# A change to a kernel

A Trainium2 kernel in Tile for eight cores. Each change is traced through the code before it is run; then its result is given, and at the end why.

## The inputs

From the reference program:

~~~python
D_MODEL = 2048
BATCH = 1
SEQ = 256
DEPTH = 2
HEAD_DIM = 128
N_HEADS_TOTAL = D_MODEL // HEAD_DIM
N_HEADS_C = N_HEADS_TOTAL // 4
N_HEADS_A = (N_HEADS_TOTAL - N_HEADS_C) // 2
N_HEADS_B = N_HEADS_TOTAL - N_HEADS_C - N_HEADS_A
DIFF_QK_DIM = HEAD_DIM // 2
WIDTH_A = N_HEADS_A * HEAD_DIM
WIDTH_B = N_HEADS_B * HEAD_DIM
WIDTH_C = N_HEADS_C * HEAD_DIM
MIX_WIDTH = WIDTH_A + WIDTH_B + WIDTH_C
IN_COLS = 3 * WIDTH_A + 3 * WIDTH_B + 2 * WIDTH_C
DILATION_PATTERNS = ((128, 1), (512, 4), (2048, 16))
BLK = 128
CHUNK = 128
ROPE_THETA = 500000.0
ROPE_FRACTION = 4
FFN_DIM = 5632
CONV_WIDTH = 3
EPS = 1e-6
kernel_name = "hybrid_dilated_diff_sgu_convffn"
_first_inputs = setup_float32
_narrow_inputs = setup_float32
~~~

The reference program's inputs, by name, type and shape, before any split over the cores:

~~~text
x: bfloat16 [1, 256, 2048]
norm_mix: bfloat16 [2, 2048]
w_in: bfloat16 [2, 2048, 5632]
lambda_q1: bfloat16 [2, 64]
lambda_k1: bfloat16 [2, 64]
lambda_q2: bfloat16 [2, 64]
lambda_k2: bfloat16 [2, 64]
diff_subln: bfloat16 [2, 128]
sgu_ln_g: bfloat16 [2, 512]
sgu_ln_b: bfloat16 [2, 512]
sgu_w: bfloat16 [2, 4, 128, 128]
sgu_b: bfloat16 [2, 4, 128]
w_out: bfloat16 [2, 2048, 2048]
norm_ffn: bfloat16 [2, 2048]
w_up: bfloat16 [2, 2048, 11264]
conv_w: bfloat16 [2, 3, 11264]
conv_b: bfloat16 [2, 11264]
w_down: bfloat16 [2, 5632, 2048]
norm_final: bfloat16 [2048]
~~~

## The kernel

This version passes the check below. Parts that the changes do not touch are left out, as marked.

~~~python
import math
import numpy as np
import concourse.bass as bass
from concourse import mybir
ALU = mybir.AluOpType
AF = mybir.ActivationFunctionType
AX = mybir.AxisListType
BF = mybir.dt.bfloat16
F32 = mybir.dt.float32
P = 128
NC = 8
D = 2048
S = 256
KT = D // P
FSH = 704
UPW = 1472
FFN = 5632
EPS = 1e-6
NEG = -1e30
ALL = ("core_a", "core_b", "hbm")
def input_shard_spec():
    return {
        "w_out": (None, None, ALL),
        "w_down": (None, ALL, None),
        "norm_ffn": (None, ALL),
        "norm_final": (ALL,),
    }
def _tables():
    def rope(head_dim):
        rd = head_dim // 4
        inv = 1.0 / (500000.0 ** (np.arange(0, rd, 2, dtype=np.float64) / rd))
        ang = np.arange(S, dtype=np.float64)[:, None] * inv[None, :]
        return np.cos(ang).T, np.sin(ang).T
    cos = np.ones((2, P, S), np.float32)
    sin = np.zeros((2, P, S), np.float32)
    perm = np.zeros((2, P, P), np.float32)
    for kind, hd, starts in ((0, 128, (0,)), (1, 64, (0, 64))):
        c, s = rope(hd)
        n = c.shape[0]
        for st in starts:
# ... lines 41 to 73 left out
    mf = np.concatenate([mask[kinds], flags], axis=2)
    return trig.astype(np.float32), mf.astype(np.float32)
def kernel(tc, ins, outs):
    import ml_dtypes
    nc = tc.nc
    V, A, G, T, SY = nc.vector, nc.scalar, nc.gpsimd, nc.tensor, nc.sync
# ... lines 80 to 87 left out
    with (
        tc.tile_pool(name="wts", bufs=1) as wts,
        tc.tile_pool(name="cst", bufs=1) as cst,
        tc.tile_pool(name="net", bufs=1) as net,
        tc.tile_pool(name="act", bufs=2) as act,
        tc.tile_pool(name="pacc", bufs=3, space=bass.MemoryType.PSUM) as pacc,
        tc.tile_pool(name="psc", bufs=1, space=bass.MemoryType.PSUM) as psc,
        tc.tile_pool(name="pmi", bufs=3, space=bass.MemoryType.PSUM) as pmi,
    ):
        xtt = wts.tile([P, 2, D], BF, tag="wup", name="xtt")
        xt = [xtt[:, h] for h in range(2)]
        identt = cst.tile([P, P], BF, name="ident")
        A.dma_start(out=identt[:], in_=d_eye[:, :])
        ident = identt[:]
        g0r = cst.tile([16, P], BF, name="g0r")
        A.dma_start(out=g0r[:], in_=ins["norm_mix"][0].rearrange("(k p) -> k p", p=P))
        rows1 = cst.tile([32, P], BF, name="rows1")
        G.memset(rows1[:], 0.0)
        lamr = cst.tile([2, 4, 64], BF, name="lamr")
        for i, n in enumerate(("lambda_q1", "lambda_k1", "lambda_q2", "lambda_k2")):
            A.dma_start(out=lamr[:, i], in_=ins[n][:, :])
        A.dma_start(out=rows1[0:2, :], in_=ins["diff_subln"][:, :])
        ctab = cst.tile([P, 2 * S + 2 * P], BF, name="ctab")
        trig, tri = ctab, ctab[:, 2 * S + P : 2 * S + 2 * P]
        mflag = cst.tile([P, 3 * P + 8], F32, name="mflag")
        mask, flag = mflag[:, 0 : 3 * P], mflag[:, 3 * P :]
        xo = cst.tile([P, 2, 256], BF, name="xo")
        def load_x(h):
            for c in range(2):
                cs = slice(1024 * c, 1024 * c + 1024)
                SY.dma_start(out=xt[h][:, cs], in_=ins["x"][0, h * P : (h + 1) * P, cs])
        def load_ctab():
            SY.dma_start(out=ctab[:], in_=d_trig[bass.ds(ps_, 1)].rearrange("a p c -> (a p) c"))
        def load_mask():
            SY.dma_start(out=mflag[:], in_=d_mask[bass.ds(ps_, 1)].rearrange("a p c -> (a p) c"))
        def load_xo():
            SY.dma_start(out=xo[:], in_=ins["x"][0].rearrange("(h p) c -> p h c", p=P)[:, :, bass.ds(ps_ * 256, 256)])
# ... lines 125 to 136 left out
        def after(d, *others):
            for o in others:
                tc.add_manual_dep(
                    d.ins, o.ins.name,
                    mybir.DependencyInfo(mybir.DependencyClass.Sync, mybir.DependencyReason.DATA),
                    reason="bound the bulk loads in flight",
                )
        def pull(out, in_, gate=None):
            d = SY.dma_start(out=out, in_=in_)
            lag = inflight[0]
            if len(bulk) >= lag:
                after(d, bulk[-lag])
            if gate is not None:
                after(d, gate)
            bulk.append(d)
        def load_in(l, gate=None):
            for j, off in ((2, voff), (0, qoff), (1, koff)):
                t = wts.tile([P, KT, 256], BF, name=f"win{j}")
                src = ins["w_in"][l].rearrange("(k p) c -> p k c", p=P)
                for c in range(4):
                    pull(t[:, c * 4 : c * 4 + 4, :], src[:, c * 4 : c * 4 + 4, bass.ds(off, 256)], gate if j == 2 and c == 0 else None)
                w_in[l][j] = t
                if l == 0 and j == 2:
                    load_x(1)
                    load_ctab()
                if l == 0 and j == 0:
                    load_mask()
        def load_out(l):
            t = wts.tile([P, KT, 256], BF, name="wout")
            for c in range(4):
                pull(t[:, c * 4 : c * 4 + 4], ins["w_out"][l].rearrange("(k p) c -> p k c", p=P)[:, c * 4 : c * 4 + 4])
            w_out[l] = t
        def load_up(l, grp):
            if l == 0 and grp == 0:
                w_up[0] = w_up[1] = wts.tile([P, KT, UPW], BF, tag="wup", name="wup")
            t = w_up[l]
            src = ins["w_up"][l].rearrange("(k p) c -> p k c", p=P)
            lo, n = 384 * grp, (384, 320)[grp]
            ks = ([0, 2, 4, 6, 8, 10, 12, 14, 16], [0, 3, 6, 9, 12, 16])[grp]
            for k0, k1 in zip(ks, ks[1:]):
                for g in range(2):
                    pull(t[:, k0:k1, g * 768 + lo : g * 768 + lo + n], src[:, k0:k1, bass.ds(ps_ * FSH + g * FFN + lo, n)])
        def fold_up(l):
            t = w_up[l]
            for c in range(2):
                G.tensor_copy(out=t[:, 8 * c : 8 * c + 8, FSH : FSH + 64], in_=t[:, 8 * c : 8 * c + 8, UPW - 64 : UPW])
        wdn = wts.tile([P, 6, D], BF, name="wdn")
        def load_dn(l, gate=None):
            for c in range(2):
                cs = slice(1024 * c, 1024 * c + 1024)
                for k in range(5):
                    pull(wdn[:, k, cs], ins["w_down"][l][k * P : (k + 1) * P, cs], gate if k == 0 and c == 0 else None)
                pull(wdn[0:64, 5, cs], ins["w_down"][l][640:704, cs])
        load_in(0)
        CV = 0
        rows = cst.tile([P, P], BF, name="rows")
        sgw = cst.tile([P, 2, 2, P], BF, name="sgw")
        sgb = cst.tile([1, 2, 2, P], BF, name="sgb")
# ... lines 195 to 197 left out
        def load_sgw(l):
            SY.dma_start(out=sgw[:, l], in_=ins["sgu_w"][l][bass.ds(coff, 2)].rearrange("g i j -> i g j"))
        load_sgw(0)
        SY.dma_start(out=sgb[:], in_=ins["sgu_b"][:, bass.ds(coff, 2), :].unsqueeze(0))
        SY.dma_start(out=rows1[2:6, :], in_=ins["sgu_ln_g"][:, bass.ds(coff * 128, 256)].rearrange("l (m p) -> l m p", p=P))
        SY.dma_start(out=rows1[6:10, :], in_=ins["sgu_ln_b"][:, bass.ds(coff * 128, 256)].rearrange("l (m p) -> l m p", p=P))
        pg_ = G.partition_id()
        grow = cst.tile([P, 256], BF, name="grow")
        def load_rows():
            G.dma_start(out=grow[:], in_=ins["norm_final"][:].unsqueeze(0).broadcast_to([P, 256]))
            G.dma_start(out=rows[88:92, :], in_=ins["norm_ffn"].rearrange("l (m p) -> l m p", p=P))
            for g in range(2):
                o = pg_ * FSH + g * FFN
                G.dma_start(out=rows[CV + 40 * g : CV + 40 * g + 30, :], in_=ins["conv_w"][:, :, bass.ds(o, 640)].rearrange("l k (t p) -> (l k) t p", p=P))
                G.dma_start(out=rows[CV + 40 * g + 30 : CV + 40 * g + 40, :], in_=ins["conv_b"][:, bass.ds(o, 640)].rearrange("l (t p) -> l t p", p=P))
                G.dma_start(out=rows[CV + 80 : CV + 86, 64 * g : 64 * g + 64], in_=ins["conv_w"][:, :, bass.ds(o + 640, 64)].rearrange("l k p -> (l k) p"))
                G.dma_start(out=rows[CV + 86 : CV + 88, 64 * g : 64 * g + 64], in_=ins["conv_b"][:, bass.ds(o + 640, 64)])
            G.dma_start(out=rows[92:94, :], in_=ins["norm_mix"][1][bass.ds(pg_ * 256, 256)].rearrange("(m p) -> m p", p=P))
            G.dma_start(out=rows[94:96, :], in_=ins["norm_final"][:].rearrange("(m p) -> m p", p=P))
        def ccol(l, j, t):
            if t == 5:
                return CV + (80 + l * 3 + j if j < 3 else 86 + l)
            g, t = (0, t) if t < 5 else (1, t - 6)
            return CV + 40 * g + ((l * 3 + j) * 5 + t if j < 3 else 30 + l * 5 + t)
        load_xo()
        load_out(0)
        load_sgw(1)
        load_up(0, 0)
        inflight[0] = 3
        load_up(0, 1)
        ones = cst.tile([P, P], F32, name="ones")
        V.memset(ones[:], 1.0)
        onesb = cst.tile([P, P], BF, name="onesb")
        V.memset(onesb[:], 1.0)
        mhalf = cst.tile([P, 2], F32, name="mhalf")
        V.memset(mhalf[:], -0.5)
        ohalf = cst.tile([P, 2], F32, name="ohalf")
        epsq = cst.tile([1, 2], F32, name="epsq")
        V.memset(epsq[:], (P * EPS) ** 0.5)
        gxf = [net.tile([P, NC * 258], BF, name=f"gx0{h}") for h in range(2)]
        gxa = [t[:, 0 : NC * 256].rearrange("p (r a f) -> p r a f", r=NC, a=2) for t in gxf]
        gxb = [net.tile([P, NC, 2, P], BF, name=f"gx1{h}")[:] for h in range(2)]
        gx = [[gxa, gxb]] * 2
        sq = [[[net.tile([P, NC, 1], F32, name=f"sq{l}{j}{h}") for h in range(2)] for j in range(2)] for l in range(2)]
        fin = [t[:].rearrange("p (r f) -> p r f", r=NC) for t in gxf]
        mixall = [[net.tile([P, NC, 2, P], BF, name=f"mx{h}") for h in range(2)]] * 2
        stat = [[net.tile([P, NC, 2], F32, name=f"st{l}{h}") for h in range(2)] for l in range(2)]
        rso = mixall
        rsi = [[net.tile([P, 16, P], BF, name=f"rsi{h}") for h in range(2)]] * 2
        outsb = [t[:] for t in gxf] + gxb + [t[:] for a in sq for b in a for t in b]
        outsb += [t[:] for t in mixall[0]] + [t[:] for a in stat for t in a]
        with (
            tc.collective(replica_groups=[list(range(8))], shared_outs=outsb, sems=40) as cc,
            tc.manual_schedule(),
        ):
            nsem = [0]
            def gather(dst, src):
                s = cc.sems[nsem[0]]
                nsem[0] += 1
                pat = "R p f -> S p R f" if len(src.shape) == 2 else "R p a f -> S p R a f"
                inc = cc.remote_dma_broadcast_einops(dst, src, remote_sem=s, repeat=pat)
                cc.wait_inc(s, inc, acquire=[dst])
            def rscatter(dst, src):
                s = cc.sems[nsem[0]]
                nsem[0] += 1
                inc = cc.remote_dma_broadcast_einops(dst, src, remote_sem=s, rearrange="R p S f -> S p R f")
                cc.wait_inc(s, inc, acquire=[dst])
            g0 = cst.tile([P, 16], F32, name="g0")
            gx0 = [gx[0][0][h].rearrange("p r a f -> p (r a) f") for h in range(2)]
            xs = [cst.tile([P, 2, P], F32, name=f"xs{h}") for h in range(2)]
            ssq0 = [cst.tile([P, 1], F32, name=f"ssq0{h}") for h in range(2)]
            def start_x(h):
                A.activation(rsi[0][h][:].rearrange("p c f -> p (c f)"), xt[h], AF.Square, scale=D**-0.5, accum_out=ssq0[h][:])
                for c in range(4):
                    tp = pmi.tile([P, 4, P], BF, name="mi")
                    for i in range(4):
                        k = c * 4 + i
                        T.transpose(tp[:, i], xt[h][:, k * P : (k + 1) * P], ident)
                    V.tensor_tensor(out=gx0[h][:, c * 4 : c * 4 + 4], in0=tp[:], in1=g0[:, c * 4 : c * 4 + 4].unsqueeze(2).broadcast_to([P, 4, P]), op=ALU.mult)
            def own_x(h):
                if True:
                    tp = pmi.tile([P, 2, P], BF, name="mi")
                    for i in range(2):
                        T.transpose(tp[:, i], xo[:, h, i * P : (i + 1) * P], ident)
                    V.tensor_copy(out=xs[h][:], in_=tp[:])
            cols = cst.tile([P, P], F32, name="cols")
            cols1 = cst.tile([P, 32], F32, name="cols1")
            nlam = cst.tile([P, 2], F32, name="nlam")
            geff = cst.tile([P, 2], F32, name="geff")
            wmT = [cst.tile([P, 2, P], BF, name=f"wmT{l}") for l in range(2)]
            BT = [cst.tile([P, 2, P], F32, name=f"BT{l}") for l in range(2)]
            def setup_cols():
                cp = pmi.tile([P, P], BF, name="mi")
                T.transpose(cp[:], rows[:], ident)
                V.tensor_copy(out=cols[:], in_=cp[:])
                V.tensor_scalar(out=cols[:, CV + 40 : CV + 80], in0=cols[:, CV + 40 : CV + 80], scalar1=0.5, scalar2=None, op0=ALU.mult)
                V.tensor_scalar(out=cols[64:128, CV + 80 : CV + 88], in0=cols[64:128, CV + 80 : CV + 88], scalar1=0.5, scalar2=None, op0=ALU.mult)
            ls = cst.tile([2, 2], F32, name="ls")
            le = cst.tile([2, 2], F32, name="le")
            lam_dd = []
            def setup_lam1():
                lp = cst.tile([2, 2, 64], F32, name="lp")
                V.tensor_tensor(out=lp[:], in0=lamr[:, 0::2], in1=lamr[:, 1::2], op=ALU.mult)
                V.tensor_reduce(out=ls[:], in_=lp[:], axis=AX.X, op=ALU.add)
            def setup_geff():
                for l in range(2):
                    V.tensor_scalar(out=geff[:, l : l + 1], in0=cols1[:, l : 1 + l], scalar1=(1.0 - lam_init[l]) * P**0.5, scalar2=flag[:, 2:3], op0=ALU.mult, op1=ALU.mult)
                V.tensor_scalar(out=ohalf[:], in0=mhalf[:], scalar1=flag[:, 2:3], scalar2=None, op0=ALU.mult)
                V.tensor_scalar(out=geff[:], in0=geff[:], scalar1=flag[:, 3:4], scalar2=flag[:, 5:6], op0=ALU.add, op1=ALU.mult)
            def setup_lam2a():
                ld = cst.tile([2, 2], F32, name="ld")
                V.tensor_tensor(out=ld[:, 0:1], in0=le[:, 1:2], in1=le[:, 0:1], op=ALU.subtract)
                dd = cst.tile([2, 2], F32, name="dd")
                V.tensor_scalar(out=dd[:], in0=ident[0:2, 0:2], scalar1=ld[:, 0:1], scalar2=None, op0=ALU.mult)
                lam_dd.append(dd)
            def setup_lam2b():
                lq = pmi.tile([P, 2], F32, name="mi")
                T.matmul(lq[:], ones[0:2, :], lam_dd[0][:], start=True, stop=True)
                for l in range(2):
                    V.tensor_scalar(out=nlam[:, l : l + 1], in0=lq[:, l : l + 1], scalar1=-lam_init[l], scalar2=flag[:, 2:3], op0=ALU.add, op1=ALU.mult)
            def setup_rows1():
                cp = pmi.tile([P, 32], BF, name="mi")
                T.transpose(cp[:], rows1[:], ident[0:32, 0:32])
                V.tensor_copy(out=cols1[:], in_=cp[:])
            def setup_sgu1(l):
                wp_ = pmi.tile([P, 2, P], BF, name="mi")
                for s in range(2):
                    T.transpose(wp_[:, s], sgw[:, l, s], ident)
                V.tensor_tensor(out=wmT[l][:], in0=wp_[:], in1=tri.unsqueeze(1).broadcast_to([P, 2, P]), op=ALU.mult)
            def setup_sgu2(l):
                ra = pmi.tile([P, 2, 2, P], F32, name="mi")
                T.matmul(ra[:, 0], onesb[:], wmT[l][:], start=True, stop=True)
                T.matmul(ra[:, 1], onesb[0:1, :], sgb[:, l], start=True, stop=True)
                rb = cst.tile([P, 2, P], F32, name="rb")
                V.tensor_copy(out=rb[:], in_=ra[:, 1])
                for s in range(2):
                    V.scalar_tensor_tensor(out=BT[l][:, s], in0=ra[:, 0, s], scalar=cols1[:, 6 + 2 * l + s : 7 + 2 * l + s], in1=rb[:, s], op0=ALU.mult, op1=ALU.add)
            junk = cst.tile([P, 1], F32, name="junk")
            def spin(n, which=1):
                t = pacc.tile([P, 2, S], F32, name="acc") if which == 2 else psc.tile([P, 2, S], F32, name=f"sc{which}")
                for _ in range(n):
                    T.matmul(t[:, 0, 0:P], onesb[:], ident, start=True, stop=True)
            def warm(fn):
                A.activation(junk[:], ones[:, 0:1], fn)
            def rsqrt(out, x, eps):
                if eps is not None:
                    G.tensor_scalar(out=out, in0=x, scalar1=eps, scalar2=None, op0=ALU.add)
                    x = out
                return G.tensor_tensor(out=out, in0=x, in1=mhalf[:, 0 : x.shape[1]], op=ALU.pow)
            class Rstd:
                def __init__(m, t):
                    m.t = t
                def __getitem__(m, i):
                    return m.t[i]
            def rstd_of(ms, eps=EPS):
                r = act.tile([P, 1], F32, name="rr", bufs=4)
                made = rsqrt(r[:], ms, eps)
                r = Rstd(r)
                r.made = made
                return r
            def diag(r):
                dg = act.tile([P, P], F32, name="dg")
                V.tensor_scalar(out=dg[:], in0=ident, scalar1=r[:], scalar2=None, op0=ALU.mult)
                return dg
            def bcast(dg):
                pr = pmi.tile([P, P], F32, name="mi")
                T.matmul(pr[:], ones[:], dg[:], start=True, stop=True)
                R = act.tile([P, P], F32, name="R", bufs=4)
                V.tensor_copy(out=R[:], in_=pr[:])
                return R
            def rstd_from(sqt):
                tot = act.tile([P, 1], F32, name="tot")
                V.tensor_reduce(out=tot[:], in_=sqt.rearrange("p r o -> p o r"), axis=AX.X, op=ALU.add)
                return rstd_of(tot[:], None)
            kT = [cst.tile([P, 2, S], BF, name="kT")] * 2
            vS = [cst.tile([P, 2, 256], BF, name="vS")] * 2
            ub = [cst.tile([P, 11, S + 2], BF, name=f"ub{l}") for l in range(1)] * 2
            G.memset(ub[0][:, :, 0:2], 0.0)
            hb = [cst.tile([P, 6, P], BF, name=f"hb{h}") for h in range(2)]
            for h in range(2):
                G.memset(hb[h][64:128, 5], 0.0)
            def sumsq(x2):
                pq = pmi.tile([P, 1], F32, name="mi")
                for m in range(2):
                    T.matmul(pq[:], x2[:, m], onesb[:, 0:1], start=(m == 0), stop=(m == 1))
                return pq
            def scaled(h, gcol):
                g = act.tile([P, 2, P], F32, name="xsg")
                for m in range(2):
                    V.tensor_scalar(out=g[:, m], in0=xs[h][:, m], scalar1=cols[:, gcol + m : gcol + m + 1], scalar2=None, op0=ALU.mult)
                return g
            def send_x(h, acc, xsg, gcol, dst, dsq):
                g = act.tile([P, 2, P], BF, name="gxs")
                for m in range(2):
                    V.scalar_tensor_tensor(out=g[:, m], in0=acc[:, m], scalar=cols[:, gcol + m : gcol + m + 1], in1=xsg[:, m], op0=ALU.mult, op1=ALU.add)
                gather(dst, g[:])
                return h, acc, dsq
            def upd(q, pool=False):
                h, acc, dsq = q
                V.tensor_tensor(out=xs[h][:], in0=xs[h][:], in1=acc[:], op=ALU.add)
                x2 = act.tile([P, 2, P], BF, name="x2")
                if pool:
                    G.tensor_tensor(out=x2[:], in0=xs[h][:], in1=xs[h][:], op=ALU.mult)
                else:
                    A.activation(x2[:], xs[h][:], AF.Square)
                return x2, dsq
            def send_sq(x2, dsq):
                pq = sumsq(x2)
                sqs = act.tile([P, 1], F32, name="sqs")
                V.tensor_scalar(out=sqs[:], in0=pq[:], scalar1=1.0 / D, scalar2=EPS / NC, op0=ALU.mult, op1=ALU.add)
                gather(dsq[:], sqs[:])
            def xk(l, j, h, k):
                return gx[l][j][h][:, k // 2, k % 2]
            class Mixer:
                def __init__(m, l, h):
                    m.l, m.h, m.qk = l, h, {}
                    m.nk = (h + 1) * P
                    m.hs = slice(h * P, (h + 1) * P)
                def pre(m):
                    l, h = m.l, m.h
                    m.r = rstd_of(ssq0[h][:]) if l == 0 else rstd_from(sq[l][0][h][:])
                def pre1(m):
                    m.dgr = diag(m.r)
                def pre2(m):
                    h = m.h
                    m.R = bcast(m.dgr)
                    m.cr = act.tile([P, 2, P], BF, name="cr")
                    V.tensor_tensor(out=m.cr[:, 0], in0=trig[:, h * P : (h + 1) * P], in1=m.R[:], op=ALU.mult)
                    V.tensor_tensor(out=m.cr[:, 1], in0=trig[:, S + h * P : S + (h + 1) * P], in1=m.R[:], op=ALU.mult)
                def pv_(m, k0=0, k1=KT):
                    if k0 == 0:
                        m.vac = pacc.tile([P, 256], F32, name="acc")
                    for k in range(k0, k1):
                        T.matmul(m.vac[:], xk(m.l, 0, m.h, k), w_in[m.l][2][:, k, :], start=(k == 0), stop=(k == KT - 1))
                def ev(m):
                    m.gv = act.tile([P, 256], F32, name="gv")
                    st = act.tile([P, 2], F32, name="stl")
                    m.gate_v = A.activation(m.gv[:], m.vac[:], AF.Gelu, scale=m.r[:], accum_out=st[:, 0:1])
                    gj = act.tile([P, 256], BF, name="gj")
                    A.activation(gj[:], m.gv[:], AF.Square, scale=512.0**-0.5, accum_out=st[:, 1:2])
                    gather(stat[m.l][m.h][:], st[:])
                def vs(m, eng=None):
                    if eng is None:
                        A.activation(vS[m.l][:, m.h], m.vac[:], AF.Copy, scale=m.r[:])
                    else:
                        V.tensor_scalar(out=vS[m.l][:, m.h], in0=m.vac[:], scalar1=m.r[:], scalar2=None, op0=ALU.mult)
                def pq_(m, c0=0, c1=4, k0=0, k1=KT):
                    for c in range(c0, c1):
                        if c % 2 == 0 and k0 == 0:
                            m.qk[c // 2] = pacc.tile([P, 2, P], F32, name="acc")
                        for k in range(k0, k1):
                            T.matmul(m.qk[c // 2][:, c % 2], w_in[m.l][c // 2][:, k, (c % 2) * P : (c % 2 + 1) * P], xk(m.l, 0, m.h, k), start=(k == 0), stop=(k == KT - 1))
                def eu(m):
                    m.uR = act.tile([P, 2, P], BF, name="uR")
                    V.tensor_tensor(out=m.uR[:], in0=m.qk[0][:], in1=m.R[:].unsqueeze(1).broadcast_to([P, 2, P]), op=ALU.mult)
                def gelu_u(m):
                    m.gu = act.tile([P, 2, P], BF, name="gu")
                    A.activation(m.gu[:], m.uR[:], AF.Gelu, scale=flag[:, 4:5])
                def raw(m, part):
                    m.rw = m.__dict__.get("rw", {})
                    m.rw[part] = act.tile([P, 2, P], BF, name="raw", bufs=3)
                    m.gate = A.activation(m.rw[part][:], m.qk[part][:], AF.Copy)
                def rope(m, part):
                    m.rope_a(part)
                    m.rope_b(part)
                def rope_a(m, part):
                    l, raw = m.l, m.rw[part]
                    rot = pmi.tile([P, 2, P], F32, name="mi")
                    T.matmul(rot[:], trig[:, 2 * S : 2 * S + P], raw[:], start=True, stop=True)
                    t1 = act.tile([P, 2, P], BF, name="t1")
                    V.tensor_tensor(out=t1[:], in0=raw[:], in1=m.cr[:, 0:1].broadcast_to([P, 2, P]), op=ALU.mult)
                    t2 = act.tile([P, 2, P], BF, name="t2")
                    V.tensor_tensor(out=t2[:], in0=rot[:], in1=m.cr[:, 1:2].broadcast_to([P, 2, P]), op=ALU.mult)
                    m.t12 = t1, t2
                def rope_b(m, part):
                    l = m.l
                    t1, t2 = m.t12
                    if part == 1:
                        V.tensor_tensor(out=kT[l][:, :, m.hs], in0=t1[:], in1=t2[:], op=ALU.add)
                        return
                    qr = act.tile([P, 2, P], BF, name="qr")
                    V.tensor_tensor(out=qr[:], in0=t1[:], in1=t2[:], op=ALU.add)
                    m.qm = act.tile([P, 2, 2, P], BF, name="qm")
                    V.tensor_scalar(out=m.qm[:, 0], in0=qr[:], scalar1=flag[:, 0:1], scalar2=None, op0=ALU.mult)
                    V.tensor_scalar(out=m.qm[:, 1], in0=qr[:], scalar1=flag[:, 1:2], scalar2=None, op0=ALU.mult)
                def sc(m):
                    m.sc_mm()
                    m.sc_t(0)
                    m.sc_t(1)
                def sc_mm(m):
                    nk, l = m.nk, m.l
                    m.mx = act.tile([P, 4], F32, name="mx")
                    m.E = act.tile([P, 2, 2, S], BF, name="E", bufs=1)
                    m.sl = act.tile([P, 4], F32, name="sl")
                    m.dg = act.tile([P, 4, P], BF, name="pdg")
                    m.scs = []
                    for s in range(2):
                        sc = psc.tile([P, 2, S], F32, name=f"sc{s}")
# ... lines 496 to 498 left out
                def sc_t(m, s):
                    nk = m.nk
                    mk = mask[:, 0:P] if m.h == 0 else mask[:, P:]
                    sm = act.tile([P, 2, S], F32, name="sm")
                    for j in range(2):
                        i = 2 * s + j
                        V.tensor_tensor_reduce(
                            out=sm[:, j, 0:nk], in0=m.scs[s][:, j, 0:nk], in1=mk, scale=1.0, scalar=3.0e38,
                            op0=ALU.add, op1=ALU.min, accum_out=m.mx[:, i : i + 1],
                        )
                        A.activation(m.E[:, s, j, 0:nk], sm[:, j, 0:nk], AF.Exp, scale=-1.0, bias=m.mx[:, i : i + 1], accum_out=m.sl[:, i : i + 1])
                def tr(m):
                    m.tr_(0)
                    m.tr_(1)
                def tr_(m, s):
                    h, l = m.h, m.l
                    if s == 0:
                        m.rl = act.tile([P, 4], F32, name="rl")
                        m.tp = pmi.tile([P, 2, 2, P], F32, name="mi")
                        m.pT = act.tile([P, 2, 2, P], BF, name="pT")
                    rl, tp = m.rl, m.tp
                    V.reciprocal(out=rl[:, 2 * s : 2 * s + 2], in_=m.sl[:, 2 * s : 2 * s + 2])
                    if s == 0:
                        V.tensor_scalar(out=m.dg[:, 0], in0=ident, scalar1=rl[:, 0:1], scalar2=None, op0=ALU.mult)
                    else:
                        A.activation(m.dg[:, 2], ident, AF.Copy, scale=rl[:, 2:3])
                    V.tensor_scalar(out=m.dg[:, 2 * s + 1], in0=ident, scalar1=rl[:, 2 * s + 1 : 2 * s + 2], scalar2=nlam[:, l : l + 1], op0=ALU.mult, op1=ALU.mult)
                    for kb in range(h + 1):
                        for j in range(2):
                            T.matmul(tp[:, s, kb], m.E[:, s, j, kb * P : (kb + 1) * P], m.dg[:, 2 * s + j], start=(j == 0), stop=(j == 1))
                def tr2(m):
                    m.tr2_(0)
                    m.tr2_(1)
                def tr2_(m, s):
                    h, pT, tp = m.h, m.pT, m.tp
                    if s == 0 or h == 0:
                        V.tensor_copy(out=pT[:, s, 0 : h + 1], in_=tp[:, s, 0 : h + 1])
                    else:
                        A.activation(pT[:, s, 0 : h + 1], tp[:, s, 0 : h + 1], AF.Copy)
                def pv1(m, dve=False):
                    h, l = m.h, m.l
                    o = pmi.tile([P, 2, P + 1], F32, name="mi")
                    T.matmul(o[:, :, P : P + 1], ones[0:1, :], epsq[:].unsqueeze(2), start=True, stop=True)
                    for s in range(2):
                        for kb in range(h + 1):
                            T.matmul(o[:, s, 0:P], m.pT[:, s, kb], vS[l][:, kb, s * P : (s + 1) * P], start=(kb == 0), stop=(kb == h))
                    os_ = act.tile([P, 2], F32, name="os")
                    oj = act.tile([P, 2, P + 1], BF, name="oj")
                    for s in range(2):
                        if dve:
                            if s == 0:
                                oc = act.tile([P, 2, P + 1], F32, name="oc")
                                V.tensor_copy(out=oc[:], in_=o[:])
                                o = oc
                            V.tensor_tensor_reduce(
                                out=oj[:, s], in0=o[:, s], in1=o[:, s], scale=1.0, scalar=0.0,
                                op0=ALU.mult, op1=ALU.add, accum_out=os_[:, s : s + 1],
                            )
                        else:
                            A.activation(oj[:, s], o[:, s], AF.Square, accum_out=os_[:, s : s + 1])
                    orr = act.tile([P, 2], F32, name="orr")
                    G.tensor_tensor(out=orr[:], in0=os_[:], in1=ohalf[:], op=ALU.pow)
                    m.o, m.orr = o, orr
                def pv2(m):
                    o, orr = m.o, m.orr
                    m.on = act.tile([P, 2, P], BF, name="on")
                    V.tensor_scalar(out=m.on[:, 0], in0=o[:, 0, 0:P], scalar1=orr[:, 0:1], scalar2=None, op0=ALU.mult)
                    V.tensor_scalar(out=m.on[:, 1], in0=o[:, 1, 0:P], scalar1=orr[:, 1:2], scalar2=None, op0=ALU.mult)
                def ln1(m):
                    l, h = m.l, m.h
                    st = stat[l][h]
                    ms = act.tile([P, 6], F32, name="ms")
                    vr = act.tile([P, 1], F32, name="vr")
                    G.tensor_tensor(out=ms[:, 0:2], in0=st[:, 6], in1=st[:, 7], op=ALU.add)
                    G.tensor_scalar(out=ms[:, 2:3], in0=ms[:, 0:1], scalar1=-1.0 / 512, scalar2=None, op0=ALU.mult)
                    G.tensor_tensor(out=ms[:, 3:4], in0=ms[:, 2:3], in1=ms[:, 2:3], op=ALU.mult)
                    G.tensor_tensor(out=ms[:, 4:5], in0=ms[:, 1:2], in1=ms[:, 3:4], op=ALU.subtract)
                    G.tensor_scalar(out=ms[:, 5:6], in0=ms[:, 4:5], scalar1=0.0, scalar2=EPS, op0=ALU.max, op1=ALU.add)
                    G.tensor_tensor(out=vr[:], in0=ms[:, 5:6], in1=mhalf[:, 0:1], op=ALU.pow)
                    m.ms, m.vr = ms, vr
                def ln2(m):
                    ms, vr = m.ms, m.vr
                    m.vh = act.tile([P, 256], BF, name="vh")
                    V.tensor_scalar(out=m.vh[:], in0=m.gv[:], scalar1=ms[:, 2:3], scalar2=vr[:], op0=ALU.add, op1=ALU.mult)
                def y(m):
                    l = m.l
                    yp = pmi.tile([P, 2, P], F32, name="mi")
                    for s in range(2):
                        T.matmul(yp[:, s], m.vh[:, s * P : (s + 1) * P], wmT[l][:, s], start=True, stop=True)
                    m.yp = yp
                def yc_(m):
                    m.yc_a()
                    m.yc_b()
                def yc_a(m):
                    l, yp = m.l, m.yp
                    m.yc = act.tile([P, 2, P], F32, name="yc")
                    for s in range(2):
                        V.scalar_tensor_tensor(out=m.yc[:, s], in0=yp[:, s], scalar=cols1[:, 2 + 2 * l + s : 3 + 2 * l + s], in1=BT[l][:, s], op0=ALU.mult, op1=ALU.add)
                def yc_b(m):
                    V.tensor_tensor(out=m.yc[:], in0=m.yc[:], in1=m.gu[:], op=ALU.mult)
                def join(m):
                    m.join_t()
                    m.join_s()
                def join_t(m):
                    m.op_ = pmi.tile([P, 2, P], BF, name="mi")
                    for s in range(2):
                        T.transpose(m.op_[:, s], m.on[:, s], ident)
                def join_s(m):
                    op_ = m.op_
                    mx_ = act.tile([P, 2, P], BF, name="mix")
                    V.scalar_tensor_tensor(out=mx_[:], in0=op_[:], scalar=geff[:, m.l : m.l + 1], in1=m.yc[:], op0=ALU.mult, op1=ALU.add)
                    gather(mixall[m.l][m.h][:], mx_[:])
            def outproj(l, h):
                acc = pacc.tile([P, 2, P], F32, name="acc")
                for m in range(2):
                    for k in range(KT):
                        T.matmul(acc[:, m], w_out[l][:, k, m * P : (m + 1) * P], mixall[l][h][:, k // 2, k % 2], start=(k == 0), stop=(k == KT - 1))
                return acc
            def outsend(l, h, acc, xsg):
                return send_x(h, acc, xsg, 88 + 2 * l, gx[l][1][h], sq[l][1][h])
            PAIRS = [(0, 6), (1, 7), (2, 8), (3, 9), (4, 10), (5,)]
            class Ffn:
                def __init__(m, l, h):
                    m.l, m.h, m.acc, m.c, m.m1 = l, h, {}, {}, {}
                def pre(m):
                    m.r = rstd_from(sq[m.l][1][m.h][:])
                    m.gate0 = m.r.made
                def pre1(m):
                    m.dgr = diag(m.r)
                def pre2(m):
                    m.R = bcast(m.dgr)
                def mm(m, p, i0=0, i1=2):
                    l, h = m.l, m.h
                    if i0 == 0:
                        m.acc[p] = pacc.tile([P, 2, P], F32, name="acc")
                    acc = m.acc[p]
                    for i, t in list(enumerate(PAIRS[p]))[i0:i1]:
                        o = t * P if t < 6 else 768 + (t - 6) * P
                        for k in range(KT):
                            T.matmul(acc[:, i], w_up[l][:, k, o : o + P], xk(l, 1, h, k), start=(k == 0), stop=(k == KT - 1))
                def ev1(m, p):
# ... lines 640 to 642 left out
                    c = m.c[p] = act.tile([P, 3, P], BF, name="cc", bufs=3)
                    m1 = act.tile([P, 2, P], BF, name="m1")
# ... lines 645 to 651 left out
                def ev1b(m, p):
                    l, h = m.l, m.h
                    u, lo, pr, c, m1 = ub[l], h * P, PAIRS[p], m.c[p], m.m1[p]
                    n = len(pr)
                    for i, t in enumerate(pr):
                        w = lambda j: cols[:, ccol(l, j, t) : ccol(l, j, t) + 1]
                        V.scalar_tensor_tensor(out=c[:, i], in0=u[:, t, lo : lo + P], scalar=w(0), in1=c[:, i], op0=ALU.mult, op1=ALU.add)
                    V.tensor_tensor(out=c[:, 0:n], in0=c[:, 0:n], in1=m1[:, 0:n], op=ALU.add)
                    m.gate = A.activation(c[:, 2], c[:, 0], AF.Tanh, scale=0.5)
                def ev2(m, p):
                    h, c = m.h, m.c[p]
                    V.scalar_tensor_tensor(out=c[:, 2], in0=c[:, 2], scalar=1.0, in1=c[:, 0], op0=ALU.add, op1=ALU.mult)
                    if p < 5:
                        V.tensor_tensor(out=hb[h][:, p], in0=c[:, 2], in1=c[:, 1], op=ALU.mult)
                    else:
                        V.tensor_tensor(out=hb[h][0:64, 5], in0=c[0:64, 2], in1=c[64:128, 0], op=ALU.mult)
            def down(l, h, filler=None, filler2=None, filler0=None):
                accs = {}
                def mms(q, ks):
                    if q not in accs:
                        if q in (1, 2):
                            accs[q] = psc.tile([P, 2, S], F32, name=f"sc{q - 1}")[:].rearrange("p a (b f) -> p (a b) f", b=2)
                        else:
                            accs[q] = pacc.tile([P, 4, P], F32, name="acc")[:]
                            if q == 3:
                                accs[4] = pmi.tile([P, 2, P], F32, name="mi")[:]
# ... lines 678 to 684 left out
                def evac(q):
                    if q == 3:
                        V.tensor_copy(out=rsi[l][h][:, 12:14], in_=accs[q][:, 0:2])
                        A.activation(rsi[l][h][:, 14:16], accs[4], AF.Copy)
                    elif q % 2 == 0:
                        A.activation(rsi[l][h][:, q * 4 : q * 4 + 4], accs[q], AF.Copy)
                    else:
                        V.tensor_copy(out=rsi[l][h][:, q * 4 : q * 4 + 4], in_=accs[q])
# ... lines 693 to 708 left out
            def sum_send(l, h, xsg):
                sm = pacc.tile([P, 2, P], F32, name="acc")
                for r in range(NC):
                    T.matmul(sm[:].rearrange("p m f -> p (m f)"), ident, rso[l][h][:, r].rearrange("p m f -> p (m f)"), start=(r == 0), stop=(r == NC - 1))
                return send_x(h, sm, xsg, 92, gx[1][0][h], sq[1][0][h])
            identF = cst.tile([P, P], F32, name="identF")
            def fin_view(h, m):
                if h == 0:
                    return fin[0]
                lo, n = ((0, 128), (NC * 128, 130))[m]
                return gxf[1][:, lo : lo + NC * n].rearrange("p (r f) -> p r f", r=NC)
            def fin_xs(h, ms):
                sm = pacc.tile([P, len(ms), P], F32, name="acc")
                for i, m in enumerate(ms):
                    T.matmul(sm[:, i], xs[h][:, m], identF[:], start=(i == 0), stop=False)
                return sm
            fin_part = act.tile([P, 2], F32, name="fpart")
            def fin_send(h, ms, sm, last):
                n = len(ms)
                for r in range(NC):
                    for i, m in enumerate(ms):
                        blk = rso[1][h][:, r, m] if h == 0 else rso[1][h][:].rearrange("p r m f -> p (r m) f")[:, m * NC + r]
                        T.matmul(sm[:, i], blk, ident, start=False, stop=(r == NC - 1 and i == n - 1))
                smf = sm[:].rearrange("p m f -> p (m f)")
                fs = act.tile([P, 129], F32, name=f"fs{h}{ms[0]}", bufs=1)
                jk = act.tile([P, 2, P], BF, name="x2")
                part = fin_part[:, ms[0] : ms[0] + 1]
                A.activation(jk[:, 0:n].rearrange("p m f -> p (m f)"), smf, AF.Square, scale=D**-0.5, accum_out=part)
                V.tensor_tensor(out=fs[:, 0 : 64 * n].bitcast(BF), in0=smf, in1=grow[:, ms[0] * P : (ms[0] + n) * P], op=ALU.mult)
                done = None
                if last:
                    if n == 2:
                        V.tensor_scalar(out=fs[:, 64 * n : 64 * n + 1], in0=part, scalar1=EPS / NC, scalar2=None, op0=ALU.add)
                    else:
                        done = V.tensor_scalar(out=fs[:, 64 * n : 64 * n + 1], in0=part, scalar1=fin_part[:, 0:1], scalar2=EPS / NC, op0=ALU.add, op1=ALU.add)
                gather(fin_view(h, ms[0]).bitcast(F32), fs[:, 0 : 64 * n + (1 if last else 0)])
                return done
            def final_out(h, r=None, rate_only=False):
                last = fin_view(h, 1)
                n = last.shape[2]
                r = r or rstd_from(last.bitcast(F32)[:, :, n // 2 - 1 : n // 2])
                if rate_only:
                    return r
                flat = rsi[1][h][:].rearrange("p c f -> p (c f)")
                ob = flat.rearrange("p (r m f) -> p r m f", r=NC, m=2)
                if h == 0:
                    V.tensor_scalar(out=flat.rearrange("p (r f) -> p r f", r=NC), in0=fin[0][:, :, 0:256], scalar1=r[:], scalar2=None, op0=ALU.mult)
                    return flat
                for c in range(4):
                    rs = slice(2 * c, 2 * c + 2)
                    for m in range(2):
                        if c < 3:
                            V.tensor_scalar(out=ob[:, rs, m], in0=fin_view(1, m)[:, rs, 0:P], scalar1=r[:], scalar2=None, op0=ALU.mult)
                        else:
                            A.activation(ob[:, rs, m], fin_view(1, m)[:, rs, 0:P], AF.Copy, scale=r[:])
                    (SY if c < 3 else A).dma_start(out=out[0, h * P : (h + 1) * P, 512 * c : 512 * c + 512], in_=flat[:, 512 * c : 512 * c + 512])
            def down_last():
                h, l, accs = 1, 1, {}
                cts = [[0, 2, 4, 6], [8, 10, 12, 14], [1, 3, 5, 7], [9, 11, 13, 15]]
                def mms(q, ks):
                    if q not in accs:
                        if q in (1, 2):
                            accs[q] = psc.tile([P, 2, S], F32, name=f"sc{q - 1}")[:].rearrange("p a (b f) -> p (a b) f", b=2)
                        else:
                            accs[q] = pacc.tile([P, 4, P], F32, name="acc")[:]
                            if q == 3:
                                accs[4] = pmi.tile([P, 2, P], F32, name="mi")[:]
                    for i, ct in enumerate(cts[q]):
                        for k in ks:
                            T.matmul(
                                accs[4][:, i - 2] if q == 3 and i > 1 else accs[q][:, i], wdn[:, k, ct * P : (ct + 1) * P], hb[h][:, k],
                                start=(k == 0 and (i == 0 or (q == 3 and i == 2))), stop=(k == 5 and (i == 3 or (q == 3 and i == 1))),
                            )
                def half(m):
                    rscatter(
                        rso[1][h][:].rearrange("p r m f -> p (r m) f")[:, m * NC : m * NC + NC],
                        rsi[1][h][:, m * NC : m * NC + NC],
                    )
                for q in range(4):
                    mms(q, range(3))
                mms(0, (3, 4, 5))
                A.activation(rsi[l][h][:, 0:4], accs[0], AF.Copy)
                mms(1, (3, 4, 5))
                V.tensor_copy(out=rsi[l][h][:, 4:8], in_=accs[1])
                half(0)
                mms(2, (3, 4, 5))
                A.activation(rsi[l][h][:, 8:12], accs[2], AF.Copy)
                mms(3, (3, 4, 5))
                V.tensor_copy(out=rsi[l][h][:, 12:14], in_=accs[3][:, 0:2])
                A.activation(rsi[l][h][:, 14:16], accs[4], AF.Copy)
                half(1)
            a, b = Mixer(0, 0), Mixer(0, 1)
            for l in range(2):
                f0, f1 = Ffn(l, 0), Ffn(l, 1)
                if l == 0:
                    warm(AF.Gelu)
                    g0p = pmi.tile([P, 16], BF, name="mi")
                    T.transpose(g0p[:], g0r[:], ident[0:16, 0:16])
                    V.tensor_copy(out=g0[:], in_=g0p[:])
                    start_x(0)
                    a.pre()
                    setup_lam1()
                    a.pre1()
                    a.pv_()
                    start_x(1)
                    b.pre()
                    a.ev()
                    a.vs()
                    b.pre1()
                    b.pv_()
                    a.pre2()
                    b.ev()
                    b.vs()
                    load_rows()
                    a.pq_(0, 1)
                    b.pre2()
                    a.pq_(1, 2)
                    a.raw(0)
                    a.eu()
                    a.gelu_u()
                    b.pq_(0, 1)
                    a.rope(0)
                    b.pq_(1, 2)
                    b.raw(0)
                    b.eu()
                    b.gelu_u()
                    setup_rows1()
                    setup_sgu1(0)
                    A.activation(le[:], ls[:], AF.Exp)
                    a.pq_(2, 3)
                    setup_sgu2(0)
                    setup_geff()
                    a.ln1()
                    a.pq_(3, 4)
                    setup_lam2a()
                    a.raw(1)
                    a.rope(1)
                    b.pq_(2, 3)
                    a.sc()
                    setup_lam2b()
                    b.pq_(3, 4)
                    a.tr_(0)
                    spin(4)
                    a.tr_(1)
                    b.raw(1)
                    spin(3)
                    a.tr2_(0)
                    a.tr2_(1)
                    a.ln2()
                    b.rope_a(0)
                    a.pv1()
                    a.y()
                    a.yc_a()
                    setup_cols()
                    spin(13)
                    a.pv2()
                    a.yc_b()
                    a.join_t()
                    spin(4, 2)
                    a.join_s()
                    b.rope_b(0)
                    b.rope_a(1)
                    b.rope_b(1)
                    own_x(0)
                    x0 = scaled(0, 88)
                    spin(11, 2)
                    b.sc_mm()
                    b.sc_t(0)
                    b.sc_t(1)
                    G.memset(wdn[64:128, 5, :], 0.0)
                    spin(4, 2)
                    o0 = outproj(0, 0)
                    b.tr_(0)
                    warm(AF.Tanh)
                    q0 = outsend(0, 0, o0, x0)
                    b.tr_(1)
                    b.ln1()
                    b.tr2_(0)
                    b.tr2_(1)
                    spin(8)
                    q0 = upd(q0, True)
                    b.ln2()
                    b.pv1()
                    A.activation(identF[:], ident, AF.Copy)
                    b.y()
                    spin(4)
                    send_sq(*q0)
                    b.yc_a()
                    f0.mm(0, 0, 1)
                    b.pv2()
                    b.yc_b()
                    b.join_t()
                    own_x(1)
                    b.join_s()
                    setup_sgu1(1)
                    f0.mm(0, 1, 2)
                    f0.pre()
                    load_dn(l, gate=f0.gate0)
                    f0.pre1()
                    f0.mm(1, 0, 1)
                    f0.pre2()
                    f0.mm(1, 1, 2)
                    setup_sgu2(1)
                    f0.ev1(0)
                    f0.mm(2)
                    f0.ev1(1)
                    f0.ev1b(0)
                else:
                    b = Mixer(1, 1)
                    spin(4)
                    a.rope(1)
                    spin(8)
                    a.ln1()
                    a.sc()
                    b.pv_(0, 12)
                    a.tr_(0)
                    b.pv_(12, 16)
                    a.tr_(1)
                    b.pq_(0, 1, 0, 4)
                    a.tr2_(0)
                    a.tr2_(1)
                    a.ln2()
                    b.pre()
                    a.pv1()
                    a.y()
                    a.yc_a()
                    b.ev()
                    b.pq_(0, 1, 4, 16)
                    a.pv2()
                    a.yc_b()
                    b.pre1()
                    b.pq_(1, 2)
                    a.join()
                    b.raw(0)
                    b.pre2()
                    b.eu()
                    b.gelu_u()
                    b.pq_(2, 3)
                    b.rope(0)
                    b.pq_(3, 4)
                    b.raw(1)
                    warm(AF.Exp)
                    b.vs()
                    x0 = scaled(0, 90)
                    o0 = outproj(1, 0)
                    q0 = outsend(1, 0, o0, x0)
                    b.rope(1)
                    q0 = upd(q0, True)
                    b.ln1()
                    spin(6, 2)
                    b.sc_mm()
                    spin(6, 2)
                    b.sc_t(0)
                    send_sq(*q0)
                    b.sc_t(1)
                    f0.mm(0, 0, 1)
                    b.tr_(0)
                    f0.mm(0, 1, 2)
                    b.tr_(1)
                    b.tr2()
# ... lines 969 to 1022 left out
                def fill0():
                    f1.pre2()
                    f1.ev1(0)
                    f1.ev1(1)
                    f1.ev1b(0)
                    f1.ev1b(1)
                    f1.ev2(0)
# ... lines 1030 to 1058 left out
                if l == 0:
                    load_up(1, 1)
                    a = Mixer(1, 0)
                    def fill():
                        warm(AF.Gelu)
                        a.pv_(0, 4)
                    def fill2():
                        a.pre()
                        a.pre1()
# ... lines 1068 to 1072 left out
                    a.vs()
                    a.pq_(0, 1)
                    a.pq_(1, 2)
                    a.raw(0)
                    q1 = upd(sum_send(l, 1, x1))
                    a.eu()
                    a.gelu_u()
                    a.pq_(2, 3)
                    a.rope(0)
                    a.pq_(3, 4)
                    a.raw(1)
                    warm(AF.Exp)
                    send_sq(*q1)
                else:
# ... lines 1087 to 1095 left out
~~~

## The check

Each version is built for the chip and then run in the instruction-level simulator with its race detector on. The run must end, and the outputs must be finite and agree with the reference within bounds. A version can fail by a data race, a semaphore race, a deadlock, NaN or inf, wrong values, a read of memory that it has not written, or a refusal by the build. The simulator fills memory that was never written with NaN and refuses most reads of bytes that still belong to an earlier tile. Tile gives a tile its slot at its first write; tiles of one tag take their slots in the order in which the code first writes them, while other ready work may be reordered; a deadlock over slots is found when the kernel is built.

## Change 1, to the kernel above

~~~diff
--- before.py
+++ after.py
@@ -302,7 +302,6 @@
             def setup_geff():
                 for l in range(2):
                     V.tensor_scalar(out=geff[:, l : l + 1], in0=cols1[:, l : 1 + l], scalar1=(1.0 - lam_init[l]) * P**0.5, scalar2=flag[:, 2:3], op0=ALU.mult, op1=ALU.mult)
-                V.tensor_scalar(out=ohalf[:], in0=mhalf[:], scalar1=flag[:, 2:3], scalar2=None, op0=ALU.mult)
                 V.tensor_scalar(out=geff[:], in0=geff[:], scalar1=flag[:, 3:4], scalar2=flag[:, 5:6], op0=ALU.add, op1=ALU.mult)
             def setup_lam2a():
                 ld = cst.tile([2, 2], F32, name="ld")
@@ -319,17 +318,23 @@
                 cp = pmi.tile([P, 32], BF, name="mi")
                 T.transpose(cp[:], rows1[:], ident[0:32, 0:32])
                 V.tensor_copy(out=cols1[:], in_=cp[:])
+                V.tensor_scalar(out=ohalf[:], in0=mhalf[:], scalar1=flag[:, 2:3], scalar2=None, op0=ALU.mult)
             def setup_sgu1(l):
                 wp_ = pmi.tile([P, 2, P], BF, name="mi")
                 for s in range(2):
                     T.transpose(wp_[:, s], sgw[:, l, s], ident)
                 V.tensor_tensor(out=wmT[l][:], in0=wp_[:], in1=tri.unsqueeze(1).broadcast_to([P, 2, P]), op=ALU.mult)
             def setup_sgu2(l):
+                sgu2b(l, sgu2a(l))
+            def sgu2a(l):
                 ra = pmi.tile([P, 2, 2, P], F32, name="mi")
                 T.matmul(ra[:, 0], onesb[:], wmT[l][:], start=True, stop=True)
                 T.matmul(ra[:, 1], onesb[0:1, :], sgb[:, l], start=True, stop=True)
                 rb = cst.tile([P, 2, P], F32, name="rb")
                 V.tensor_copy(out=rb[:], in_=ra[:, 1])
+                return ra, rb
+            def sgu2b(l, rab):
+                ra, rb = rab
                 for s in range(2):
                     V.scalar_tensor_tensor(out=BT[l][:, s], in0=ra[:, 0, s], scalar=cols1[:, 6 + 2 * l + s : 7 + 2 * l + s], in1=rb[:, s], op0=ALU.mult, op1=ALU.add)
             junk = cst.tile([P, 1], F32, name="junk")
@@ -828,37 +833,39 @@
                     a.gelu_u()
                     b.pq_(0, 1)
                     a.rope(0)
+                    a.pq_(2, 3)
                     b.pq_(1, 2)
                     b.raw(0)
                     b.eu()
                     b.gelu_u()
+                    a.pq_(3, 4)
+                    a.raw(1)
+                    A.activation(le[:], ls[:], AF.Exp)
                     setup_rows1()
                     setup_sgu1(0)
-                    A.activation(le[:], ls[:], AF.Exp)
-                    a.pq_(2, 3)
-                    setup_sgu2(0)
-                    setup_geff()
                     a.ln1()
-                    a.pq_(3, 4)
+                    a.rope(1)
+                    rab = sgu2a(0)
                     setup_lam2a()
-                    a.raw(1)
-                    a.rope(1)
-                    b.pq_(2, 3)
+                    b.pq_(2, 3, 0, 6)
                     a.sc()
                     setup_lam2b()
-                    b.pq_(3, 4)
+                    b.pq_(2, 3, 6, 16)
+                    b.pq_(3, 4, 0, 5)
                     a.tr_(0)
-                    spin(4)
+                    b.pq_(3, 4, 5, 10)
                     a.tr_(1)
+                    b.pq_(3, 4, 10, 16)
                     b.raw(1)
-                    spin(3)
                     a.tr2_(0)
                     a.tr2_(1)
                     a.ln2()
-                    b.rope_a(0)
+                    sgu2b(0, rab)
                     a.pv1()
                     a.y()
+                    b.rope_a(0)
                     a.yc_a()
+                    setup_geff()
                     setup_cols()
                     spin(13)
                     a.pv2()
~~~

### Trace

1. Hunks in order.
 - `setup_geff` loses the `ohalf` write. `setup_rows1` gains it: SBUF `ohalf`, reading `mhalf` and `flag`.
 - `setup_sgu2` splits into `sgu2a` (PSUM `ra`, tag "mi", and SBUF `rb`) and `sgu2b` (writes `BT[l]`).
 - In the l == 0 schedule, `a.pq_(2, 3)`, `a.pq_(3, 4)` and `a.raw(1)` move up (tags "acc", "raw"). The `le` Exp precedes `setup_rows1`, and `a.ln1` precedes `a.rope(1)`.
 - `b.pq_(2..4)` is cut into k ranges between attention steps. `spin(4)` and `spin(3)` go (tag "sc1").
 - `sgu2b(0, rab)` comes before `a.pv1()`, `b.rope_a(0)` after `a.y()`, and `setup_geff()` after `a.yc_a()`.
 - Partly unseen: `_tables`, `down`, `ev1`, `mms` and `sc_mm`. The changed lines do not edit them.

2. Is `ohalf` written before use, from written sources? `mhalf` is filled by `V.memset(mhalf[:], -0.5)`. `flag` is a slice of `mflag`, loaded by `load_mask`, and is already read by `gelu_u` (`scale=flag[:, 4:5]`) before `setup_rows1`. The first reader is `G.tensor_tensor(out=orr[:], in0=os_[:], in1=ohalf[:]...)` in `a.pv1()`, much later. The operands are [P, 2] F32 with a [P, 1] scalar in SBUF, so the instruction is legal. `setup_rows1` is called once in the printed code. The new writer closes it.

3. Does the late `setup_geff()` starve a reader? `geff` is read in `join_s` as `scalar=geff[:, m.l : m.l + 1]`. The first `a.join_s()` follows `spin(4, 2)`, after `setup_geff()`. Its inputs `cols1` and `flag` are older. Both layer columns are filled there.

4. `sgu2a`/`sgu2b`: `wmT[0]` comes from `setup_sgu1(0)`, two calls earlier than `sgu2a(0)`. `BT[0]` is first read in `a.yc_a()`, after `sgu2b(0, rab)`. `setup_sgu2(1)` still runs both halves, and its `rb` (tag "rb", cst, bufs=1) is written long after the l = 0 one was read. Python resolves `sgu2a` and `sgu2b` at call time, when both exist. In `ra`, 2 × 2 × 128 × 4 = 2048 bytes make one bank. Its two start=True matmuls write disjoint columns and neither accumulates further, so clearing bits leaves the first half's data intact, as the Trainium skill's PSUM page says that only bits are cleared.

5. `ra` now lives longer. Does tag "mi" (3 slots) run out? First writes from `a.rope(1)` on are:
 - rot, released by `t2`.
 - `ra`, live until `sgu2b`.
 - `lq` in `setup_lam2b`, released by the `nlam` writes.
 - `m.tp` in `a.tr_(0)`, live until `a.tr2_(1)`.

 `a.sc()` uses psc. At `tp`, at most `ra`, `lq` and `tp` are live, which is three. Nothing else takes "mi" before `sgu2b`. It fits.

6. After `sgu2b` the order is `o` (pv1), `yp` (y), rot (`b.rope_a(0)`), `cp` (`setup_cols`). `o` stays live until `a.pv2()`, which follows `setup_cols()` and `spin(13)`. Does `cp` have to wait for `o`? By `cp`'s first write, rot was released by `in0=rot[:]` in `t2`, and `yp` by `a.yc_a()`. Both come earlier in the order. A strictly rotating pool would hand `cp` the slot of `o`, and the wait would form a cycle with `V.tensor_copy(out=cols[:], in_=cp[:])` ahead of `pv2` on the same engine. Slots, however, are taken from the free ones rather than by position, so `cp` takes a released slot. `op_` in `join_t` then finds ample room.

7. Tag "acc" (3 slots). `a.vac` and `b.vac` are released by `a.vs` and `b.vs`. Then `a.qk[0]` (released by `a.raw(0)` and `a.eu`), `b.qk[0]` and `a.qk[1]` at the moved `a.pq_(2, 3)` make three at most. `b.raw(0)`/`b.eu` release `b.qk[0]`, and `a.raw(1)` releases `a.qk[1]`. `b.qk[1]` follows. `spin(4, 2)` and `outproj` come after `b.raw(1)`. No cycle appears.

8. Cut loops of `b.pq_`.
 - Call (2, 3, 0, 6): c = 2, k0 = 0, allocates `qk[1]`; k = 0 has start=True, and k = 1 to 5 add.
 - Call (2, 3, 6, 16): no allocation, k = 6 to 15, stop at 15.
 - Call (3, 4, 0, 5): c % 2 = 1, no allocation; start=True at k = 0 on the second half.
 - Calls (5, 10) and (10, 16): the last matmul is k = 15.

 Does the c = 3 start clear an open group? The PSUM page says that a start clears the whole bank's bits, but c = 2 has finished its 16 terms. Between the pieces PE writes sc0, sc1, `lq` and `tp`, which sit in other banks. Two live tiles never share one, so the c = 2 partial sum survives `a.sc()`. `b.raw(1)` reads after k = 15. For a, c = 2 and c = 3 are likewise sequential, with b's matmuls in another tile.

9. Does the early `a.pq_(2, 3)` create a wait cycle with weight loads? `win1` is pulled inside `load_in(0)`, ungated, ahead of `load_up(0, 0)` on SY. The `wup` slot waits for `xt` to be released by `start_x`, already issued on PE and ACT. The load of `win1` depends on none of the moved matmuls.

10. The "raw" tag has 3 slots. a0 ends in `a.rope(0)`; b0 lives to `b.rope_a(0)`; a1 ends in `a.rope(1)`; b1 takes a0's slot. The t1/t2 pair of b is held from `b.rope_a(0)` to `b.rope_b(0)` with no other rope between. `kT` h = 0 is written by `a.rope(1)` before `a.sc()`.

11. `le` is written by the ACT Exp from `ls` (`setup_lam1`) before `setup_lam2a`. `nlam` still precedes `a.tr_(0)`. `a.ln1` on GpSimd reads `stat` rows whose gather was issued in `a.ev()`. Moving `a.rope(1)` behind it in the text puts no new op on GpSimd, since rope uses PE and VectorE. Only `spin` matmuls were dropped, and nothing reads their tile. `b.raw(1)` gains no wait on them.

12. Weighing: no write is lost, no bits are cleared under an open group, and all tags fit. The riskiest access is `cp` in `setup_cols` taking a "mi" slot while `o` is held. It is closed by `in0=rot[:]` and `a.yc_a()` having released two slots first. The residual doubt is how the builder picks among slots. The forecast is a pass.

Verdict before the run: it passes the check (chance of passing: 80 in 100).

### Result

The version passed the check.

## Why change 1 passed

A near version read memory that it had not written, or went out of bounds:

~~~text
concourse.bass_interp.WorkerFailure: Worker process crashed during simulation: 1 (exit code 1), 3 (exit code 1), 5 (exit code 1), 6 (exit code 1), 8 (exit code 1)
Worker 1 raised RuntimeError: Attempt to read data for sbuf tensor ohalf_206 (id: 27) accessed memory that's uninitialized
(The other workers' errors are in this exception's `raised`, and on stderr.)
~~~

From that version to this one:

~~~diff
--- before.py
+++ after.py
@@ -303,5 +303,4 @@
                 for l in range(2):
                     V.tensor_scalar(out=geff[:, l : l + 1], in0=cols1[:, l : 1 + l], scalar1=(1.0 - lam_init[l]) * P**0.5, scalar2=flag[:, 2:3], op0=ALU.mult, op1=ALU.mult)
-                V.tensor_scalar(out=ohalf[:], in0=mhalf[:], scalar1=flag[:, 2:3], scalar2=None, op0=ALU.mult)
                 V.tensor_scalar(out=geff[:], in0=geff[:], scalar1=flag[:, 3:4], scalar2=flag[:, 5:6], op0=ALU.add, op1=ALU.mult)
             def setup_lam2a():
@@ -320,4 +319,5 @@
                 T.transpose(cp[:], rows1[:], ident[0:32, 0:32])
                 V.tensor_copy(out=cols1[:], in_=cp[:])
+                V.tensor_scalar(out=ohalf[:], in0=mhalf[:], scalar1=flag[:, 2:3], scalar2=None, op0=ALU.mult)
             def setup_sgu1(l):
                 wp_ = pmi.tile([P, 2, P], BF, name="mi")
~~~

The easiest break was the first read of `ohalf`. `a.pv1()` runs `G.tensor_tensor(out=orr[:], in0=os_[:], in1=ohalf[:], op=ALU.pow)`, while `setup_geff()` now stands behind `a.yc_a()`, after that call.

In the near version the only write of `ohalf` is still inside `setup_geff`, so the read is issued before any write. Its message says so: sbuf tensor `ohalf_206` "accessed memory that's uninitialized". The message does not name the reading instruction; it is likely this one, the only printed reader.

In this version the write `V.tensor_scalar(out=ohalf[:], in0=mhalf[:], scalar1=flag[:, 2:3], ...)` stands in `setup_rows1`, called before `a.pv1()`. Its sources are ready: `mhalf` by memset, `flag` by `load_mask`. In the kernel before the change, `setup_geff()` itself ran ahead of `a.ln1()`, which protected the read.

The other product, `geff`, could move late because `join_s` first reads it after the new place of `setup_geff()`. The deciding rule, that a buffer which a `tensor_tensor` reads, as `ohalf` here, needs a write traced before its first read, comes from the code's order and the message.

On a chip. No chip run of this version is shown, and a pass in the simulator leaves that open.

The trace in hindsight. Step 2 decided it: it found the new writer in `setup_rows1`, its written sources, and the first reader in `a.pv1()`. Step 3 did the same for `geff`.

Step 4 is false in "two calls earlier than `sgu2a(0)`": after `setup_sgu1(0)` come `a.ln1()`, `a.rope(1)`, then `sgu2a(0)`, so it is three calls earlier; the order still holds.

Step 6 rested on slots being taken from the free ones, which no printed line shows. The pass shows that no deadlock over slots arose in this build; it does not show which slot `cp` took. Step 11 is false in "Moving `a.rope(1)` behind it": `a.rope(1)` already stood behind `a.ln1()` before the change, and still does, so nothing depends on it. Step 5 rested partly on the left-out lines of `sc_mm`.

To carry over. When a setup routine that fills several buffers is moved later, check the first reader of each buffer separately: here `geff` could wait until `join_s`, but `ohalf` was needed in `pv1`.
